# A change to a kernel

A Trainium2 kernel in Tile. Each change is traced through the code before it is run; then its result is given, and at the end why.

## The reference

~~~python
import numpy as np
def setup_inputs():
    batch, seq_len, hidden = 8, 1024, 2048
    return {
        "x": np.random.randn(batch, seq_len, hidden).astype(np.float32),
        "gamma": np.random.randn(hidden).astype(np.float32),
        "eps": np.float32(1e-5),
    }
def reference(x: np.ndarray, gamma: np.ndarray, eps: np.float32) -> np.ndarray:
    rms = np.sqrt(np.mean(x ** 2, axis=-1, keepdims=True) + eps)
    out = gamma * x / rms
    return (out * (1 / (1 + np.exp(-out)))).astype(np.float32)
import numpy as _np_drawn
_drawn = setup_inputs
def setup_inputs():
    _np_drawn.random.seed(199216027)
    return _drawn()
~~~

## The kernel

This version passes the check below.

~~~python
from contextlib import ExitStack
import concourse.bass as bass
import concourse.tile as tile
from concourse import bass_utils, mybir
from concourse._compat import with_exitstack
ACT = mybir.ActivationFunctionType
ALU = mybir.AluOpType
@with_exitstack
def kernel_body(
    ctx: ExitStack,
    tc: tile.TileContext,
    x: bass.AP,
    gamma: bass.AP,
    eps: bass.AP,
    out: bass.AP,
):
    nc = tc.nc
    P = nc.NUM_PARTITIONS
    bf16 = mybir.dt.bfloat16
    f32 = mybir.dt.float32
    x2 = x.flatten_outer_dims()
    o2 = out.flatten_outer_dims()
    n, d = x2.shape
    ntiles = n // P
    BUFS, LEAD = 23, 16
    singles = ctx.enter_context(tc.tile_pool(name="singles", bufs=1))
    pool = ctx.enter_context(tc.tile_pool(name="pool", bufs=BUFS))
    small = ctx.enter_context(tc.tile_pool(name="small", bufs=8))
    xts = {}
    def load(i):
        xt = pool.tile([P, d], f32, name="xt")
        nc.sync.dma_start(out=xt, in_=x2[i * P:(i + 1) * P])
        xts[i] = xt
    grow = singles.tile([1, d], f32)
    nc.sync.dma_start(out=grow, in_=bass.AP(tensor=gamma.tensor, offset=gamma.offset, ap=[[d, 1], gamma.ap[0]]))
    g = singles.tile([P, d], f32)
    nc.gpsimd.partition_broadcast(g, grow)
    half = singles.tile([P, 1], f32)
    nc.gpsimd.memset(half, -0.5)
    sq = singles.tile([P, d], bf16)
    for i in range(LEAD):
        load(i)
    for i in range(ntiles):
        xt = xts.pop(i)
        ss = small.tile([P, 1], f32, name="ss")
        nc.scalar.activation(out=sq, in_=xt, func=ACT.Square, accum_out=ss)
        var = small.tile([P, 1], f32, name="var")
        nc.gpsimd.tensor_scalar(out=var, in0=ss, scalar1=1.0 / d, scalar2=float(eps),
                                op0=ALU.mult, op1=ALU.add)
        rstd = small.tile([P, 1], f32, name="rstd")
        nc.gpsimd.tensor_tensor(out=rstd, in0=var, in1=half, op=ALU.pow)
        nc.vector.scalar_tensor_tensor(out=xt, in0=xt, scalar=rstd, in1=g,
                                       op0=ALU.mult, op1=ALU.mult)
        nc.scalar.activation(out=xt, in_=xt, func=ACT.Silu)
        nc.sync.dma_start(out=o2[i * P:(i + 1) * P], in_=xt)
        if i + LEAD < ntiles:
            load(i + LEAD)
_INS = ['x', 'gamma', 'eps']
_OUTS = [((8, 1024, 2048), 'float32')]
_NUMBERS = {'eps': 9.999999747378752e-06}
def kernel(**inputs):
    import numpy as _np
    import concourse.bacc as _bacc
    import concourse.tile as _tile
    from concourse import mybir as _mybir
    from concourse.bass_utils import run_bass_kernel_spmd as _run
    nc = _bacc.Bacc("TRN2", target_bir_lowering=False, num_devices=1)
    arrays, args = {}, []
    for name in _INS:
        if name in _NUMBERS:
            args.append(_NUMBERS[name])
            continue
        a = _np.ascontiguousarray(inputs[name])
        if a.dtype.kind in "iu":
            a = a.astype(_np.int64)
        arrays[f"in_{name}_dram"] = a
        args.append(nc.dram_tensor(f"in_{name}_dram", a.shape, _mybir.dt.from_np(a.dtype), kind="ExternalInput").ap())
    for i, (shape, dtype) in enumerate(_OUTS):
        dt = _mybir.dt.from_np(_np.dtype(dtype))
        args.append(nc.dram_tensor(f"out_{i}_dram", shape, dt, kind="ExternalOutput").ap())
    with _tile.TileContext(nc) as tc:
        kernel_body(tc, *args)
    r = _run(nc, [arrays], core_ids=[0])
    got = tuple(r.results[0][f"out_{i}_dram"] for i in range(len(_OUTS)))
    return got[0]
~~~

## The check

Each version is built for the chip and then run in the instruction-level simulator with its race detector on. The run must end, and the outputs must be finite and agree with the reference within bounds. A version can fail by a data race, a semaphore race, a deadlock, NaN or inf, wrong values, a read of memory that it has not written, or a refusal by the build. The simulator fills memory that was never written with NaN and refuses most reads of bytes that still belong to an earlier tile. Tile gives a tile its slot at its first write; tiles of one tag take their slots in the order in which the code first writes them, while other ready work may be reordered; a deadlock over slots is found when the kernel is built. The race detector takes semaphore waits and drains, with what follows from them, as order. Queue order serves between TensorE's matmuls and transposes, except in the row-tile case below; on another engine it does not order a compute instruction's write after an earlier compute instruction's read, whatever the distance. It also counts as data races, when nothing orders them, two engines on one PSUM bank and 32-partition quadrant, reads included; two matmuls from different row tiles of one tiling mode into one bank and quadrant; and two Pool instructions in which different Q7 cores both read or both write the same 16 partitions, the cores being counted from each operand's start partition. A wait on an engine's compute instruction covers its earlier compute instructions. Most reads of SBUF or PSUM bytes last written under another tensor's name are refused, padding included.

## Change 1, to the kernel above

~~~diff
--- before.py
+++ after.py
@@ -16,45 +16,70 @@
 ):
     nc = tc.nc
     P = nc.NUM_PARTITIONS
-    bf16 = mybir.dt.bfloat16
     f32 = mybir.dt.float32
     x2 = x.flatten_outer_dims()
     o2 = out.flatten_outer_dims()
     n, d = x2.shape
-    ntiles = n // P
-    BUFS, LEAD = 23, 16
+    J = 4
+    BUFS, LEAD = 6, 4
+    nblk = n // (P * J)
+    xb = x2.rearrange("(b p j) d -> b p (j d)", p=P, j=J)
+    ob = o2.rearrange("(b p j) d -> b p (j d)", p=P, j=J)
     singles = ctx.enter_context(tc.tile_pool(name="singles", bufs=1))
     pool = ctx.enter_context(tc.tile_pool(name="pool", bufs=BUFS))
-    small = ctx.enter_context(tc.tile_pool(name="small", bufs=8))
-    xts = {}
-    def load(i):
-        xt = pool.tile([P, d], f32, name="xt")
-        nc.sync.dma_start(out=xt, in_=x2[i * P:(i + 1) * P])
-        xts[i] = xt
-    grow = singles.tile([1, d], f32)
-    nc.sync.dma_start(out=grow, in_=bass.AP(tensor=gamma.tensor, offset=gamma.offset, ap=[[d, 1], gamma.ap[0]]))
+    small = ctx.enter_context(tc.tile_pool(name="small", bufs=4))
+    psum = ctx.enter_context(tc.tile_pool(name="psum", bufs=1, space=bass.MemoryType.PSUM))
     g = singles.tile([P, d], f32)
-    nc.gpsimd.partition_broadcast(g, grow)
-    half = singles.tile([P, 1], f32)
-    nc.gpsimd.memset(half, -0.5)
-    sq = singles.tile([P, d], bf16)
-    for i in range(LEAD):
-        load(i)
-    for i in range(ntiles):
-        xt = xts.pop(i)
-        ss = small.tile([P, 1], f32, name="ss")
-        nc.scalar.activation(out=sq, in_=xt, func=ACT.Square, accum_out=ss)
-        var = small.tile([P, 1], f32, name="var")
+    half = singles.tile([P, J], f32)
+    junk_a = psum.tile([P, d], f32, name="junk_a")
+    junk_v = psum.tile([P, d], f32, name="junk_v")
+    blocks, rstds = {}, {}
+    def load(b):
+        xt = pool.tile([P, J * d], f32, name="xt")
+        nc.sync.dma_start(out=xt, in_=xb[b])
+        blocks[b] = xt
+    def row(b, j):
+        return blocks[b][:, j * d:(j + 1) * d]
+    def stats(b):
+        ss = small.tile([P, J], f32, name="ss")
+        for j in range(J):
+            if j == J - 1:
+                nc.vector.tensor_tensor_reduce(
+                    out=junk_v, in0=row(b, j), in1=row(b, j), scale=1.0, scalar=0.0,
+                    op0=ALU.mult, op1=ALU.add, accum_out=ss[:, j:j + 1])
+            else:
+                nc.scalar.activation(out=junk_a, in_=row(b, j), func=ACT.Square,
+                                     accum_out=ss[:, j:j + 1])
+        var = small.tile([P, J], f32, name="var")
         nc.gpsimd.tensor_scalar(out=var, in0=ss, scalar1=1.0 / d, scalar2=float(eps),
                                 op0=ALU.mult, op1=ALU.add)
-        rstd = small.tile([P, 1], f32, name="rstd")
+        rstd = small.tile([P, J], f32, name="rstd")
         nc.gpsimd.tensor_tensor(out=rstd, in0=var, in1=half, op=ALU.pow)
-        nc.vector.scalar_tensor_tensor(out=xt, in0=xt, scalar=rstd, in1=g,
-                                       op0=ALU.mult, op1=ALU.mult)
-        nc.scalar.activation(out=xt, in_=xt, func=ACT.Silu)
-        nc.sync.dma_start(out=o2[i * P:(i + 1) * P], in_=xt)
-        if i + LEAD < ntiles:
-            load(i + LEAD)
+        rstds[b] = rstd
+    def finish(b):
+        for j in range(J):
+            nc.vector.scalar_tensor_tensor(out=row(b, j), in0=row(b, j), scalar=rstds[b][:, j:j + 1],
+                                           in1=g, op0=ALU.mult, op1=ALU.mult)
+            if j % 2:
+                pair = blocks[b][:, (j - 1) * d:(j + 1) * d]
+                nc.scalar.activation(out=pair, in_=pair, func=ACT.Silu)
+        nc.sync.dma_start(out=ob[b], in_=blocks.pop(b))
+        del rstds[b]
+    with tc.manual_schedule():
+        grow = pool.tile([P, J * d], f32, name="xt")
+        nc.sync.dma_start(out=grow[0:1, 0:d],
+                          in_=bass.AP(tensor=gamma.tensor, offset=gamma.offset, ap=[[d, 1], gamma.ap[0]]))
+        for b in range(LEAD):
+            load(b)
+        nc.gpsimd.memset(half, -0.5)
+        nc.gpsimd.partition_broadcast(g, grow[0:1, 0:d])
+        stats(0)
+        for b in range(nblk):
+            if b + 1 < nblk:
+                stats(b + 1)
+            finish(b)
+            if b + LEAD < nblk:
+                load(b + LEAD)
 _INS = ['x', 'gamma', 'eps']
 _OUTS = [((8, 1024, 2048), 'float32')]
 _NUMBERS = {'eps': 9.999999747378752e-06}
~~~

### Trace

**1. The hunks in order.**
- Constants: `J = 4`, `BUFS, LEAD = 6, 4`, `nblk = n // (P * J)`. `sq`, its bf16 dtype and the [1, d] `grow` go.
- `xb`/`ob`: x and out are regrouped as "(b p j) d -> b p (j d)".
- Pools: `pool` has 6 slots of [P, 8192] f32. `small` has 4 slots each for `ss`, `var`, `rstd`, now [P, 4]. A new PSUM pool holds `junk_a` and `junk_v`, [P, 2048] f32 each.
- `stats(b)`: three ScalarE Squares into `junk_a`, one VectorE `tensor_tensor_reduce` into `junk_v`, then two Pool instructions.
- `finish(b)`: four in-place VectorE products, two ScalarE Silus over pairs of rows, one store.
- Driver: inside `tc.manual_schedule()`. `grow` is now a tile named "xt", and the stats run one block ahead.

**2. Shapes and indices.** n = 8 × 1024 = 8192 and P × J = 512, so nblk = 16. In `xb[b]` partition p holds rows 512b + 4p to 512b + 4p + 3, contiguous, 8192 elements. `ob` uses the same grouping, so column block j of a tile goes back to the row it came from. The mean runs within one `row(b, j)` of 2048 columns, and `1.0 / d` still uses d = 2048. Each DMA of `xb[b]` or `ob[b]` has 128 partitions outermost with contiguous 32 KiB runs, so descriptor counts stay small.

**3. Does SBUF hold it?** Pool: 6 × 32 KiB = 192 KiB. `g`: 8 KiB. `half` and the twelve `small` slots hold 16 bytes each per partition, below 1 KiB after padding. The total is about 200.5 KiB. The Trainium skill's SBUF page leaves about 208 KiB usable, and the earlier version held 23 × 8 + 8 + 8 + 4 = 204 KiB. This rests on `name="xt"` putting `grow` in the tag of the loads; both calls carry that explicit name. A tag taken from the variable `grow` would ask for another 192 KiB. The name was written out for that tile too, so one shared tag is the reading taken.

**4. PSUM space and banks.** Each junk tile takes 2048 × 4 = 8 KiB, four banks; two take 16 KiB, all eight banks. Could ScalarE and VectorE meet in one bank? ScalarE writes only `junk_a` and VectorE writes only `junk_v`; both are live for the kernel's length in a pool with separate tags, so their four-bank ranges are disjoint. Nothing else touches PSUM, and Pool's operands `ss`, `var`, `half`, `rstd`, `g`, `grow` are all in SBUF.

**5. Are the new operands legal?** The PSUM page of the Trainium skill lets both engines write 4-byte dtypes, and f32 is that. The one-bank limit is stated for a matmul output; 2048 elements lie within ScalarE's 4K PSUM free-dimension figure. `tensor_tensor_reduce` reads two SBUF inputs with the same start partition, computes x·x, and adds along the row from 0.0 into `ss[:, 3:4]`, the same quantity that Square with `accum_out` gives. Its accumulator and inputs are f32. The Silu over `pair` is [P, 4096] in SBUF, within limits. Pow on [P, 4] with `half` [P, 4] has matching shapes.

**6. Who writes `ss` before Pool reads it?** For block 0, ScalarE writes columns 0, 1, 2 and VectorE column 3. `tensor_scalar(out=var, in0=ss...)` reads all four, so it depends on both engines, and Tile tracks those reads-after-writes. No column is left unwritten. At block 4 the `ss` slot of block 0 returns. Could VectorE write its column before Pool read the old one? VectorE has already used `rstds[0]` in `finish(0)`, issued before `stats(4)`, and that follows Pool's read of `ss` of block 0.

**7. In-place products against the statistics.** `finish(b)` overwrites `row(b, j)`, which Square or the reduce read earlier. For j = 3 the reader is VectorE itself, where queue order alone would not serve. The product takes `scalar=rstds[b][:, j:j + 1]`; `rstd` comes from `var`, which comes from `ss`, which Pool reads only after the reduce and the Squares complete. The RAW chain through Pool orders every overwrite after every such read.

**8. Silu and store.** At j = 1 `pair` covers columns 0 to 4095, at j = 3 columns 4096 to 8191. Each Silu reads two VectorE outputs and waits for them; the next products touch other columns. The store reads the whole block after both Silus. `blocks.pop(b)` happens only there, after the last `row(b, j)`.

**9. Slots of "xt", by hand.** First writes in order: `grow` slot 0, loads 0 to 3 in slots 1 to 4. Trip b = 0 runs stats(1), finish(0), load(4) in slot 5. Trip 1 issues load(5), which needs `grow`'s slot. Its only reader is `partition_broadcast`, issued before stats(0) and needing just the first DMA. Trip 2 issues load(6), which needs block 0's slot; store 0 precedes it on the sync queue by two loads and a store. Trip 7 issues load(11), in block 5's slot, whose store came in trip 5. Trip 11 issues load(15), the last; trips 12 to 15 load nothing, and trip 15 skips stats(16). Slot cycle? None: each awaited release comes earlier in program order.

**10. Engine queues under fixed order.** ScalarE runs three Squares of block 0, three of block 1, two Silus of block 0, and so on. VectorE runs reduce 0, reduce 1, four products of block 0. Pool runs memset, broadcast, then pairs for 0, 1, 2. Every wait points backwards, so keeping program order cannot close a cycle. Two `rstd` tiles are live at most, against four slots. How `tc.manual_schedule()` is implemented is not printed; it lies within the TileContext, whose dependencies come from tile accesses.

**11. Broadcast and leftovers in `grow`.** Only `grow[0:1, 0:d]` is written, and only that range is read. The rest of that slot is filled by load(5) before any read. `g` is fully written before the first product, and `half` before the first pow. All Pool operands start at partition 0, so each core keeps its own 16 partitions among the elementwise instructions, and the swap of memset and broadcast changes no data.

**12. Repeated writes of the junk tiles.** `junk_a` is written by ScalarE alone and `junk_v` by VectorE alone. Neither is read, so no write-after-read arises; Tile tracks write-after-write on them.

**13. Weighing.** No failing place was found. The riskiest new access is VectorE overwriting row 3 after its own reduce read it, closed by `scalar=rstds[b][:, j:j + 1]` through `ss`. What remains uncertain is the builder's view of `name="xt"`, `tc.manual_schedule()` and `tensor_tensor_reduce`. The forecast is that the version should pass.

Verdict before the run: it passes the check (chance of passing: 82 in 100).

### Result

The version passed the check. It also gave the right result on a Trainium2 chip.

## Why change 1 passed

A near version was refused by the build:

~~~text
AssertionError: Activation output 0 (junk_a0_69): the access pattern [[1, 128], [0, 2048]] ([step, count] pairs, steps in elements) names some elements more than once. No semaphore wait can go between two writes of one instruction, and bass does not define which of them stays (an accumulating DMA loses additions). Name each element once, or split the instruction into several, each waiting for the one before to complete.
  line 108, in kernel: kernel_body(tc, *args)
  line 77, in kernel_body: stats(0)
  line 52, in stats: nc.scalar.activation(out=junk_a[j % 2].to_broadcast([P, d]), in_=row(b, j), func=ACT.Square,
~~~

From that version to this one:

~~~diff
--- before.py
+++ after.py
@@ -17,5 +17,4 @@
     nc = tc.nc
     P = nc.NUM_PARTITIONS
-    bf16 = mybir.dt.bfloat16
     f32 = mybir.dt.float32
     x2 = x.flatten_outer_dims()
@@ -33,6 +32,6 @@
     g = singles.tile([P, d], f32)
     half = singles.tile([P, J], f32)
-    junk_a = [psum.tile([P, 1], f32, name=f"junk_a{k}") for k in range(2)]
-    junk_v = [psum.tile([P, 1], f32, name=f"junk_v{k}") for k in range(2)]
+    junk_a = psum.tile([P, d], f32, name="junk_a")
+    junk_v = psum.tile([P, d], f32, name="junk_v")
     blocks, rstds = {}, {}
     def load(b):
@@ -47,8 +46,8 @@
             if j == J - 1:
                 nc.vector.tensor_tensor_reduce(
-                    out=junk_v[b % 2].to_broadcast([P, d]), in0=row(b, j), in1=row(b, j), scale=1.0, scalar=0.0,
+                    out=junk_v, in0=row(b, j), in1=row(b, j), scale=1.0, scalar=0.0,
                     op0=ALU.mult, op1=ALU.add, accum_out=ss[:, j:j + 1])
             else:
-                nc.scalar.activation(out=junk_a[j % 2].to_broadcast([P, d]), in_=row(b, j), func=ACT.Square,
+                nc.scalar.activation(out=junk_a, in_=row(b, j), func=ACT.Square,
                                      accum_out=ss[:, j:j + 1])
         var = small.tile([P, J], f32, name="var")
~~~

The likeliest break was the discarded elementwise output of `stats`. Square and `tensor_tensor_reduce` are run for `accum_out`, but each must still write 2048 elements per partition somewhere. Here `junk_a = psum.tile([P, d], f32, name="junk_a")` and its `junk_v` twin give each element its own address: 2048 × 4 bytes = 8 KiB, four banks each, all eight together. ScalarE writes only the first and VectorE only the second.

The near version kept [P, 1] tiles and passed `junk_a[j % 2].to_broadcast([P, d])`. The build refused that output because its pattern `[[1, 128], [0, 2048]]` names one element 2048 times per partition, and the message says no wait can go between two writes of one instruction. The deciding rule comes from the message; the skill pages state it only for DMA destinations. The message names the ScalarE line. The `junk_v` broadcast has the same form and would likely be refused too (not run).

The in-place products are safe as well: `scalar=rstds[b][:, j:j + 1]` depends on `ss`, hence on every reader of the rows.

The trace in hindsight. The forecast was right. Steps 4 and 5 carry it: full-width PSUM outputs, in separate banks, legal in dtype. Neither asked whether an output names each element once, the fault of the near version; this version does not have it.

Step 9 is false in "by two loads and a store": between store 0 and load(6) the sync queue holds load(4), store 1, load(5) and store 2, two loads and two stores. The slot argument stands.

Step 3 guessed that `name="xt"` sets the tag; the pass settles it, since a further 192 KiB would not fit. Step 10 left `tc.manual_schedule()` unseen; the pass shows that this use builds and runs without deadlock.

To carry over. When a change gives an instruction a throwaway output beside `accum_out`, check that the output pattern names each element once and, if it is in PSUM, that its full width fits and that no other engine touches the same bank and 32-partition quadrant with nothing to order the two.
